# A change to a kernel

A Trainium2 kernel in raw Bass. Each change is traced through the code before it is run; then its result is given, and at the end why.

## The inputs

From the reference program:

~~~python
D_MODEL = 1024
BATCH = 1
SEQ = 256
DEPTH = 2
DEC_BATCH = 1
DEC_SEQ = 64
PAST_LEN = 256
CHUNK = 64
EPS = 1e-6
F32 = jnp.float32
D_RNN = 512
RNN_BLOCKS = 8
RNN_BLOCK = D_RNN // RNN_BLOCKS
CONV_W = 4
LRU_C = 8.0
D_POOL = 512
POOL_WINDOWS = (2, 4, 8, 16)
POOL_GROUPS = 4
POOL_GROUP = D_POOL // POOL_GROUPS
POOL_HIST = 15
N_HEADS = 8
HEAD_DIM = 64
ROT_DIM = HEAD_DIM // 4
ROPE_THETA = 500000.0
D_ATT = N_HEADS * 2 * HEAD_DIM
Q_BLOCK = 128
N_BRANCH = 3
IN_COLS = 2 * D_RNN + D_POOL + 3 * D_ATT + N_BRANCH * D_MODEL
PEER_HEADS = 8
D_KEY = 256
N_KEYS = 128
N_EXPERTS = N_KEYS * N_KEYS
PEER_TOPK = 16
PEER_BLOCK = 256
kernel_name = 'hybrid_rglru_pool_diffattn_peer_stream_step'
~~~

The reference program's inputs, by name, type and shape:

~~~text
x_prompt: float32 [1, 256, 1024]
x_sample: float32 [1, 64, 1024]
cache_k: float32 [2, 1, 256, 8, 2, 64]
cache_v: float32 [2, 1, 256, 8, 128]
state_conv: float32 [2, 1, 3, 512]
state_lru: float32 [2, 1, 512]
state_pool: float32 [2, 1, 15, 512]
norm1_g: float32 [2, 1024]
w_in: float32 [2, 1024, 7680]
conv_w: float32 [2, 4, 512]
conv_b: float32 [2, 512]
lru_wa: float32 [2, 8, 64, 64]
lru_ba: float32 [2, 512]
lru_wx: float32 [2, 8, 64, 64]
lru_bx: float32 [2, 512]
lru_L: float32 [2, 512]
pool_w: float32 [2, 4, 128, 128]
pool_scale: float32 [2, 512]
lam_q1: float32 [2, 64]
lam_k1: float32 [2, 64]
lam_q2: float32 [2, 64]
lam_k2: float32 [2, 64]
subln_g: float32 [2, 128]
proj_a: float32 [2, 512, 1024]
proj_b: float32 [2, 512, 1024]
proj_c: float32 [2, 1024, 1024]
w_out: float32 [2, 1024, 1024]
norm2_g: float32 [2, 1024]
peer_wq: float32 [2, 1024, 2048]
peer_subkeys: float32 [2, 2, 128, 128]
peer_u: float32 [2, 16384, 1024]
peer_v: float32 [2, 16384, 1024]
final_g: float32 [1024]
~~~

## The kernel

This version passes the check below. Parts that the changes do not touch are left out, as marked.

~~~python
from contextlib import ExitStack
import numpy as np
import concourse.bass as bass
from concourse import mybir
F32 = mybir.dt.float32
U32 = mybir.dt.uint32
ALU = mybir.AluOpType
ACT = mybir.ActivationFunctionType
AX_X = mybir.AxisListType.X
P = 128
DEPTH, D_MODEL, SEQ, DEC_SEQ, PAST = 2, 1024, 256, 64, 256
TOK = SEQ + DEC_SEQ
TILES = 3
TOKD = TILES * P
KC = D_MODEL // P
D_RNN = D_POOL = 512
RC = D_RNN // P
CONV_W, POOL_HIST, CHUNK = 4, 15, 64
HEADS, HD = 8, 64
# ... lines 20 to 24 left out
PH, NK, TOPK = 8, 128, 16
# ... lines 26 to 37 left out
ROW = dict(conv_state=0, pool_state=3, lru_state=18, conv_w=19, conv_b=23, lru_ba=24, lru_bx=25,
           lru_L=26, pool_scale=27)
NROW = 28
ST_CP, ST_PP, ST_CS, ST_PS, ST_LP, ST_LS = 0, 3, 18, 21, 36, 37
UNIT = 256
SLOTS = 5
# ... lines 44 to 50 stand in the diff
    + [x for h in range(PH - 2) for x in ((2, h), (1, h + 2))] + [(2, PH - 2), (2, PH - 1)]
UNITS = len(ORDER)
STEPS = [(n, g) for n, (t, _) in enumerate(ORDER) for g in range(PICKS_T[t] // GROUP)]
GROUPS = len(STEPS)
# ... lines 55 to 90 stand in the diff
    with ctx:
        def sb(name, shape, dt=F32):
            return ctx.enter_context(nc.sbuf_tensor(name, shape, dt))
        started = []
        def signal(name, per_layer, unit=1, start=0):
            s = Signal(ctx.enter_context(nc.semaphore(name)), per_layer, unit, start)
            if start:
                started.append(s)
            return s
        def landing(name, per_layer):
            return signal(name, per_layer, 16)
        def parts(name, size):
# ... lines 103 to 115 left out
            return cut
        X = sb("X", [P, TILES, D_MODEL])
# ... lines 118 to 130 stand in the diff
        SALL0 = cut(2 * PH, NK, at=0)
        HN0 = cut(D_MODEL)
# ... lines 133 to 135 left out
        CAND2 = cut(TOPK, TOPK)
        UVX = cut(ROW_UV)
# ... lines 138 to 145 stand in the diff
        RG = cut(RC, XC_W)
        IG = cut(RC, XC_W)
# ... lines 148 to 159 left out
        MT0 = cut(KC, P)
# ... lines 161 to 167 left out
        rows = cut(D_RNN, at=10672)
# ... lines 169 to 199 left out
        DG = GC[:, D_MODEL:D_MODEL + N_DG * CHUNK].rearrange("p (n c) -> p n c", n=N_DG)
# ... lines 201 to 216 left out
        IDX = sb("IDX", [P, 2, TOPK], U32)
# ... lines 218 to 226 left out
        def bank(i, a=0, b=512):
            return ps[:, i * 512 + a:i * 512 + b]
        setup = signal("setup", 0)
# ... lines 230 to 236 stand in the diff
        qkv_used = [signal(f"qkv_used{i}", HEADS // 2, start=1) for i in range(2)]
        cache_in = [landing(f"cache_in{i}", 2 * HEADS // 2) for i in range(2)]
        layer_done = signal("layer_done", 4, start=1)
# ... lines 240 to 249 left out
        nt_ev = signal("nt_ev", 2 * TILES * TURNS)
# ... lines 251 to 292 left out
        ga_ps = signal("ga_ps", GB * N_BRANCH)
# ... lines 294 to 304 stand in the diff
        mb_ev = signal("mb_ev", CHUNKS)
        mt_ready = signal("mt_ready", 1)
        xb_ps = signal("xb_ps", GB)
        xb_ev = signal("xb_ev", GB)
        x_done = signal("x_done", 2)
        wq012_in = [landing(f"wq012_in{i}", 1) for i in range(AHEAD)]
        wqh_in = landing("wqh_in", 2 * (PH - AHEAD))
        wqh_used = signal("wqh_used", 2 * (PH - AHEAD))
        pq_ps = signal("pq_ps", Q_BLOCKS)
        pq_ev = signal("pq_ev", Q_BLOCKS)
        sc_ps = signal("sc_ps", Q_BLOCKS)
        sc_ev = signal("sc_ev", Q_BLOCKS)
# ... lines 317 to 324 stand in the diff
        dg_ready = signal("dg_ready", PICKS)
        shifted = signal("shifted", 2)
# ... lines 327 to 334 stand in the diff
            def row(name, n=1):
                return rows[ROW[name]:ROW[name] + n, :]
            def diag(t, half):
                a = half * HD
                return t[a:a + HD, :, a:a + HD]
            def blocks(w, half):
                return w[l].rearrange("(c two) i j -> two i c j", two=2)[half]
# ... lines 342 to 365 left out
        small_in = landing("small_in", NSMALL)
        block = ctx.enter_context(nc.Block())
        @block.sync
        def _(sp):
            for t in range(2):
# ... lines 371 to 376 stand in the diff
                at = 0
                for k, src in enumerate(srcs):
                    c = src.shape[0] // P
                    i = sp.dma_start(W[:, slot, at:at + c, :], src.rearrange("(c p) n -> p c n", p=P))
                    at += c
                    i.then_inc(w_in_slot[slot].sem, 16)
            with sp.Fori(0, DEPTH) as l:
                def ff_unit(u):
# ... lines 385 to 399 stand in the diff
                with sp.Fori(0, HEADS // 2) as g:
                    for par in range(2):
                        h = g * 2 + par
                        sp.wait_ge(*qkv_used[par].at(l, g))
                        for part in range(3):
                            col = COL_Q + part * HEADS * HW + h * HW
                            sp.dma_start(
                                WQKV[par][:, :, part * HW:(part + 1) * HW],
                                w_in[l, :, bass.ds(col, HW)].rearrange("(c p) n -> p c n", p=P))\
# ... lines 409 to 411 left out
                            .then_inc(cache_in[par].sem, 16)
# ... lines 413 to 419 stand in the diff
                    sp.dma_start(two(W[:, slot].rearrange("p c n -> p (c n)")), src.rearrange("k p m -> p k m"))\
                        .then_inc(w_in_slot[slot].sem, 16)
                def half(i, src):
                    return sp.dma_start(WH[i].rearrange("p c n -> p (c n)"), src)
                for u in range(GB):
                    for b in range(5):
                        blocks(b, FF_USES[b] + u, merge_w[l, b, 2 * u:2 * u + 2])
                sp.wait_ge(*yt_ps.at(l, HEADS))
# ... lines 428 to 449 stand in the diff
                    half(5, query_w[l, 2 * AHEAD + n]).then_inc(wqh_in.sem, 16)
                def rest_out(u):
                    if u < 2:
                        for i in range(2 * u, 2 * u + 2):
# ... lines 454 to 476 stand in the diff
            sp.dma_start(y_sample[0], HN[2][0:DEC_SEQ, :]).then_inc(stored.sem, 16)
            sp.wait_ge(stored.sem, 3 * 16)
        @block.gpsimd
        def _(pool):
# ... lines 481 to 484 left out
            pool.memset(rows[:, :], 0.0).then_inc(setup.sem, 1)
# ... lines 486 to 501 left out
            pool.dma_start(PINV[:, :, :], pool_inv.partition_broadcast(P)).then_inc(loaded_t.sem, 16)
# ... lines 503 to 527 left out
            table = peer_uv.rearrange("l e d -> (l e) d")
            def gathers(l, n):
                t, first = ORDER[n][0], GROUP * STEPS.index((n, 0))
# ... lines 531 to 543 stand in the diff
                        rotary(l, g, par)
# ... lines 545 to 553 left out
                pool.drain().then_inc(layer_done.sem, 1)
                pool.wait_ge(*layer_done.at(l, 4))
        @block.tensor
        def _(pe):
            pe.wait_ge(setup.sem, 13)
            def norm_turn(l, n, tiles):
                for t in tiles:
                    pe.wait_ge(*hn_ready.at(l, n * TILES + t + 1))
                    for a in range(TURNS):
                        done = (n * TILES + t) * TURNS + a
                        if done >= 2:
                            pe.wait_ge(*nt_ev.at(l, done - 1))
                        for c in range(KC // TURNS):
                            i = pe.transpose(bank(TURN_BANK[n][t] + a, c * P, (c + 1) * P),
                                             HN[t][:, (a * KC // TURNS + c) * P:(a * KC // TURNS + c + 1) * P],
                                             ident[:, :])
                        i.then_inc(nt_ps.sem, 1)
            def qkv(l, h, par, tiles):
                for t in tiles:
# ... lines 573 to 584 left out
                    if t == TILES - 1:
                        pe.drain().then_inc(qkv_used[par].sem, 1)
            def gate(l, u, b):
                pe.wait_ge(*sga_ev.at(l, u * N_BRANCH + (b + 1 - N_BRANCH)))
                pe.wait_ge(*w_in_slot[b].at(l, FF_USES[b] + u + 1))
# ... lines 590 to 593 left out
                pe.drain().then_inc(w_used[b].sem, 1)
            def branches(l, u):
                pe.wait_ge(*m0_ev.at(l, u))
                pe.wait_ge(*w_in_slot[3].at(l, FF_USES[3] + u + 1))
# ... lines 598 to 601 left out
                pe.drain().then_inc(w_used[3].sem, 1)
                pe.wait_ge(*w_in_slot[4].at(l, FF_USES[4] + u + 1))
# ... lines 604 to 607 left out
                pe.drain().then_inc(w_used[4].sem, 1)
            def merged_turn(l, u):
# ... lines 610 to 614 left out
                                     ident[:, :])
# ... lines 616 to 651 stand in the diff
                    pe.wait_ge(*xb_ev.at(l, 1))
                pe.wait_ge(*w_in_slot[u % 2].at(l, BEFORE_REST[u % 2] + u // 2 + 1))
                for t in range(2):
                    for c in range(KC):
                        i = pe.matmul(two(bank(4 + u % 3, t * UNIT, (t + 1) * UNIT)), MT[:, c, t * P:(t + 1) * P],
                                      W2[u % 2][:, :, c, :], start=c == 0, stop=c == KC - 1)
                i.then_inc(xb_ps.sem, 1)
                pe.drain().then_inc(w_used[u % 2].sem, 1)
            def first_queries(l, h, k):
                if k == 0 and h >= 1:
                    pe.wait_ge(*sc_ev.at(l, h))
                if h >= AHEAD:
                    pe.wait_ge(*wqh_in.at(l, 2 * (h - AHEAD) + k + 1))
# ... lines 665 to 670 left out
                if k == 1:
                    i.then_inc(pq_ps.sem, 1)
                if h >= AHEAD:
                    pe.drain().then_inc(wqh_used.sem, 1)
# ... lines 675 to 679 left out
            def rest_queries(l, h):
                slot = h % 2
                pe.wait_ge(*sc_ev.at(l, PH + h - 1))
                pe.wait_ge(*w_in_slot[slot].at(l, BEFORE_Q[slot] + h // 2 + 1))
# ... lines 684 to 687 left out
                i.then_inc(pq_ps.sem, 1)
                pe.drain().then_inc(w_used[slot].sem, 1)
            def rest_scores(l, h):
                pe.wait_ge(*pq_ev.at(l, PH + h + 1))
# ... lines 692 to 696 left out
            def head(l, g, par, nxt):
# ... lines 698 to 751 left out
                pe.drain().then_inc(cache_free.sem, 1)
            def experts(l, s):
                t = ORDER[STEPS[s][0]][0]
                acc = ACC[t]
# ... lines 756 to 762 stand in the diff
                                for half in range(2):
                                    r = slice(half * CHUNK, (half + 1) * CHUNK)
                                    o = ((half + swap) % 2) * CHUNK
                                    n = (acc + 2 * half + d) * 512
# ... lines 767 to 774 stand in the diff
                    for k in range(2):
# ... lines 776 to 778 left out
                        for c in range(KC):
# ... lines 780 to 782 left out
                    pe.drain().then_inc(w_used[FF_SLOT[u]].sem, 1)
# ... lines 784 to 836 left out
                for u in range(GB):
                    branches(l, u)
                    if u + 1 < GB:
                        for b in range(N_BRANCH):
                            gate(l, u + 1, b)
# ... lines 842 to 858 stand in the diff
                    first_queries(l, 0, k)
# ... lines 860 to 866 stand in the diff
                    first_queries(l, 2, k)
                chunk(l, 2)
                first_scores(l, 2)
                for s in range(GROUPS):
# ... lines 871 to 876 left out
                    h = AHEAD + s // 4
                    if h < PH:
                        if s % 4 < 2:
                            first_queries(l, h, s % 4)
                        if s % 4 == 2:
# ... lines 882 to 888 stand in the diff
                        if at == 0:
                            if h == 0:
                                pe.wait_ge(*nt_ev.at(l, 2 * TILES * TURNS))
# ... lines 892 to 897 stand in the diff
        def _(act):
            act.wait_ge(setup.sem, 13)
            act.wait_ge(loaded_x.sem, 4 * 16)
            def squares(tiles):
                for t in tiles:
                    act.activation(HN[t], X[:, t, :], ACT.Square, accum_out=ss[:, t:t + 1])
                    act.drain()
                    act.activation(sd[:, t:t + 1], ss[:, t:t + 1], ACT.Sqrt, bias=eps_c[:, :], scale=1.0 / D_MODEL)\
                        .then_inc(sq_done.sem, 1)
            def turned(l, n, tiles):
                for t in tiles:
                    for a in range(TURNS):
                        act.wait_ge(*nt_ps.at(l, (n * TILES + t) * TURNS + a + 1))
                        act.activation(HT[:, a * KC // TURNS:(a + 1) * KC // TURNS, t * P:(t + 1) * P],
                                       bank(TURN_BANK[n][t] + a).rearrange("p (c k) -> p c k", k=P), ACT.Copy)\
                            .then_inc(nt_ev.sem, 1)
# ... lines 914 to 946 left out
            def weights(l, s):
                act.wait_ge(*av_ready.at(l, s + 1))
                act.activation(GV[:, :], AV[:, :], ACT.Gelu).then_inc(gv_ready.sem, 1)
# ... lines 950 to 962 stand in the diff
                        n, c = 2 * u + k, 2 * j + k
                        act.wait_ge(*ff_ps.at(l, n + 1))
                        src = bank(4 + n % 2, 0, TOK)
# ... lines 966 to 972 left out
                        act.drain().then_inc(ff_ev.sem, 1)
# ... lines 974 to 978 left out
                act.drain()
# ... lines 980 to 990 left out
                act.drain()
                for c in range(RC):
                    act.activation(DEC[:, c, :], RG[:, c, :], ACT.Exp, scale=nsp[:, c:c + 1])
                act.drain()
                for c in range(RC):
                    act.activation(RG[:, c, :], RG[:, c, :], ACT.Tanh, scale=nsp[:, c:c + 1])
                act.drain().then_inc(decay.sem, 1)
# ... lines 998 to 1014 left out
                def gates(u):
                    if u >= 2:
                        act.wait_ge(*m0_ev.at(l, u - 1))
                    for b in range(N_BRANCH):
                        act.wait_ge(*ga_ps.at(l, u * N_BRANCH + b + 1))
                        act.activation(SGA[:, u % 2, b, :], bank(b, 0, UNIT), ACT.Sigmoid).then_inc(sga_ev.sem, 1)
# ... lines 1021 to 1031 left out
                def chunk(c):
                    act.wait_ge(*cb_ps.at(l, c + 1))
                    if c >= 2:
                        act.wait_ge(*mb_ev.at(l, c - c % 2))
                    if c % 2 == 0:
                        act.activation(SG[:, 0:2, :], two(bank(4, 0, 2 * REST)), ACT.Sigmoid).then_inc(sb_ev.sem, 1)
                    else:
                        act.activation(SG[:, 2, :], bank(5, 0, REST), ACT.Sigmoid).then_inc(sb_ev.sem, 1)
                def first_queries(h):
                    act.wait_ge(*pq_ps.at(l, h + 1))
                    act.activation(QS[:, :, 0:P], two(bank(7, 0, 2 * P)), ACT.Copy).then_inc(pq_ev.sem, 1)
# ... lines 1043 to 1046 left out
                def rest_queries(h):
                    act.wait_ge(*pq_ps.at(l, PH + h + 1))
                    act.activation(QS[:, :, 0:UNIT], two(bank(4 + 2 * (h % 2))), ACT.Copy).then_inc(pq_ev.sem, 1)
                def rest_scores(h):
                    act.wait_ge(*sc_ps.at(l, PH + h + 1))
# ... lines 1052 to 1054 left out
                def shift(t):
                    act.wait_ge(*uv_free.at(l, DONE_T[t]))
# ... lines 1057 to 1061 left out
                act.wait_ge(*xa_ev.at(l, GB))
# ... lines 1063 to 1074 left out
                for s in range(GROUPS):
                    weights(l, s)
                    if s + AHEAD - 1 < CHUNKS:
                        chunk(s + AHEAD - 1)
                    h = AHEAD + s // 4
                    if h < PH:
                        if s % 4 == 2:
# ... lines 1082 to 1091 stand in the diff
                        rest_queries(h)
                    if 0 <= h < PH and at == 1:
# ... lines 1094 to 1100 left out
                    if s == BEGIN_T[1] + 1:
                        act.wait_ge(*x_done.at(l, 1))
                        squares([0])
                    if s * GROUP == DONE_T[1]:
                        shift(1)
# ... lines 1106 to 1111 stand in the diff
        @block.vector
        def _(dve):
            dve.wait_ge(setup.sem, 13)
            dve.wait_ge(loaded_x.sem, 4 * 16)
            def fence():
                dve.drain()
            def normed(l, n, t):
                dve.wait_ge(*sq_done.at(l, n * TILES + t + 1))
                dve.reciprocal(rstd[:, t:t + 1], sd[:, t:t + 1])
                fence()
                dve.wait_ge(*gain_in.at(l, n + 1))
                dve.scalar_tensor_tensor(out=HN[t], in0=X[:, t, :], scalar=rstd[:, t:t + 1],
                                         in1=G, op0=ALU.mult, op1=ALU.mult).then_inc(hn_ready.sem, 1)
            def head(l, g, par):
# ... lines 1126 to 1130 left out
                dve.drain().then_inc(kt_ev.sem, 1)
# ... lines 1132 to 1146 left out
                for t in range(TILES):
# ... lines 1148 to 1156 left out
                    dve.drain().then_inc(p_ready.sem, 1)
# ... lines 1158 to 1205 left out
            def indices(t, half):
# ... lines 1207 to 1232 left out
                dve.drain().then_inc(idx_ready.sem, 1)
            def gates(l, unit, half):
                dve.wait_ge(*gex_ready.at(l, unit + 1))
                dve.reciprocal(GRC[:, :], GSM[:, half:half + 1])
                fence()
                dve.tensor_scalar(GATE[:, :], GEX[:, half, :], GRC[:, :], None, ALU.mult)
                fence()
# ... lines 1240 to 1247 stand in the diff
                dve.wait_ge(*gv_ready.at(l, s + 1))
                a = g * GROUP
# ... lines 1250 to 1255 left out
                dve.drain().then_inc(wv_ready.sem, 1)
            def route(l, n, parts):
                t, h = ORDER[n]
                for part in parts:
                    if part == 0:
                        dve.wait_ge(*sc_ev.at(l, (PH if t else 0) + h + 1))
                        best_keys(t, h)
                    elif part == 1:
                        candidates()
                    elif part == 2:
                        best_pairs(l, n)
# ... lines 1267 to 1273 stand in the diff
                    dve.tensor_tensor(SG[:, 0:2, :], SG[:, 0:2, :], two(bank(6, 0, 2 * REST)), ALU.mult)
                    fence()
                    dve.tensor_tensor(SG[:, 0, :], SG[:, 0, :], SG[:, 1, :], ALU.add).then_inc(mb_ev.sem, 1)
                    fence()
                else:
                    dve.tensor_tensor(SG[:, 2, :], SG[:, 2, :], bank(5, REST, 2 * REST), ALU.mult)
                    fence()
                    dve.tensor_tensor(MT[:, dc, 0:REST], SG[:, 0, :], SG[:, 2, :], ALU.add).then_inc(mb_ev.sem, 1)
                    if c + 1 == CHUNKS:
                        fence()
                        dve.tensor_copy(MT[:, :, REST:2 * P], MT[:, :, P:REST]).then_inc(mt_ready.sem, 1)
            def rest_output(l, u):
                dve.wait_ge(*xb_ps.at(l, u + 1))
                x = X[:, 1:3, u * UNIT:(u + 1) * UNIT]
                dve.tensor_tensor(x, x, two(bank(4 + u % 3)), ALU.add).then_inc(xb_ev.sem, 1)
            def clear(t):
                dve.memset(ps[:, ACC[t] * 512:(ACC[t] + 4) * 512], 0.0).then_inc(acc_clear.sem, 1)
            def add_experts(l, t):
                dve.wait_ge(*uv_free.at(l, DONE_T[t]))
# ... lines 1293 to 1300 left out
                else:
# ... lines 1302 to 1310 stand in the diff
                    dve.tensor_tensor_reduce(LAMV[:, 2 * a, :], LAMV[:, 2 * a, :], LAMV[:, 2 * a + 1, :], 1.0, 0.0,
                                             ALU.mult, ALU.add, LD[:, a:a + 1])
                dve.tensor_tensor(SUBG[:, :], SUBG[:, :], LCON[:, 1:2], ALU.mult)
                dve.drain().then_inc(lam_dot.sem, 1)
# ... lines 1315 to 1326 left out
                dve.drain().then_inc(sp_in.sem, 1)
# ... lines 1328 to 1335 left out
                dve.wait_ge(*nt_ev.at(l, TILES * TURNS))
# ... lines 1337 to 1356 left out
                dve.drain().then_inc(xc_ready.sem, 1)
# ... lines 1358 to 1376 left out
                dve.drain().then_inc(d_ready.sem, 1)
# ... lines 1378 to 1384 left out
                dve.drain().then_inc(oma.sem, 1)
# ... lines 1386 to 1406 left out
                dve.drain().then_inc(so_ready.sem, 1)
# ... lines 1408 to 1416 left out
                dve.drain().then_inc(sso_ready.sem, 1)
# ... lines 1418 to 1423 left out
                dve.drain().then_inc(on_ready.sem, 1)
                for u in range(GB):
# ... lines 1426 to 1434 left out
                    dve.tensor_tensor(M0[:, u * UNIT:(u + 1) * UNIT], sg[0], sg[2], ALU.add).then_inc(m0_ev.sem, 1)
                for n in range(GB):
                    dve.wait_ge(*xa_ps.at(l, n + 1))
                    x = X[:, 0, n * UNIT:(n + 1) * UNIT]
# ... lines 1439 to 1446 stand in the diff
                    n, g = STEPS[s]
                    t = ORDER[n][0]
                    if g == 0:
                        gates(l, n, n % 2)
# ... lines 1451 to 1466 stand in the diff
                    if s * GROUP == DONE_T[1] + GROUP:
                        add_experts(l, 1)
# ... lines 1469 to 1487 stand in the diff
def constants():
    pos = np.concatenate([np.arange(SEQ), PAST + np.arange(DEC_SEQ), PAST + np.arange(DEC_SEQ)])
# ... lines 1490 to 1494 left out
    pool_inv = (1.0 / counts).astype(np.float32)
# ... lines 1496 to 1498 left out
def kernel(**inputs):
# ... lines 1500 to 1505 left out
    rows = {"peer_uv": _np.concatenate([inputs["peer_u"], inputs["peer_v"]], axis=-1)}
    def blocks(w):
        l, d, m = w.shape
# ... lines 1509 to 1514 stand in the diff
    for name, a in [(n, inputs[n]) for n in _INS] + list(constants().items()) + list(rows.items()):
        a = _np.ascontiguousarray(a)
        arrays[f"in_{name}_dram"] = a
        args.append(nc.dram_tensor(f"in_{name}_dram", a.shape, _mybir.dt.from_np(a.dtype), kind="ExternalInput").ap())
    for i, shape in enumerate(_OUTS):
        args.append(nc.dram_tensor(f"out_{i}_dram", shape, _mybir.dt.float32, kind="ExternalOutput").ap())
# ... lines 1521 to 1523 left out
~~~

## The check

Each version is built for the chip and then run in the instruction-level simulator with its race detector on. The run must end, and the outputs must be finite and agree with the reference within bounds. A version can fail by a data race, a semaphore race, a deadlock, NaN or inf, wrong values, a read of memory that it has not written, or a refusal by the build. The simulator fills memory that was never written with NaN and refuses most reads of bytes that still belong to an earlier tile.

## Change 1, to the kernel above

~~~diff
--- before.py
+++ after.py
@@ -44,7 +44,6 @@
 HB = D_RNN // UNIT
 GB = D_MODEL // UNIT
 GROUP = 4
-RING = 10
 ROW_UV = 2 * D_MODEL
 PICKS_T = (TOPK, TOPK, TOPK // 2)
 ORDER = [(0, h) for h in range(PH)] + [(1, 0), (1, 1)]\
@@ -55,36 +54,47 @@
 PICKS = GROUPS * GROUP
 DONE_T = [GROUP * (1 + max(s for s, (n, _) in enumerate(STEPS) if ORDER[n][0] == t)) for t in range(TILES)]
 BEGIN_T = [min(s for s, (n, _) in enumerate(STEPS) if ORDER[n][0] == t) for t in range(TILES)]
-RING_USES = [(PICKS - r + RING - 1) // RING for r in range(RING)]
+JOIN = [0] * 10 + [84, 160]
+SLOT_OF, PREV, NTH = [], [], []
+for _p in range(PICKS):
+    _last = [max([q for q in range(_p) if SLOT_OF[q] == r], default=r - len(JOIN)) if JOIN[r] <= _p else PICKS
+             for r in range(len(JOIN))]
+    _r = _last.index(min(_last))
+    PREV.append(max(_last[_r], -1))
+    NTH.append(SLOT_OF.count(_r))
+    SLOT_OF.append(_r)
+RING_USES = [SLOT_OF.count(r) for r in range(len(JOIN))]
 N_DG = 8
 ACC = (0, 0, 4)
 FF_UNITS = ((0, 0), (0, 1), (2, 0), (2, 1), (1, 0), (1, 1))
-FF_SLOT = (2, 0, 1, 3, 4, 2)
+FF_SLOT = (0, 2, 3, 4, 1, 0)
 FF_NTH = (0, 0, 0, 0, 0, 1)
-FF_USES = [1, 1, 2, 1, 1]
-BEFORE_OUT = [FF_USES[i] + GB for i in range(SLOTS)]
-BEFORE_REST = [BEFORE_OUT[i] + (i < GB) for i in range(SLOTS)]
+FF_USES = [2, 1, 1, 1, 1]
+BEFORE_REST = [FF_USES[i] + GB for i in range(SLOTS)]
 BEFORE_Q = [BEFORE_REST[i] + 2 for i in range(2)]
 SLOT_USES = [BEFORE_Q[i] + PH // 2 for i in range(2)] + BEFORE_REST[2:]
 CHUNKS = 2 * KC
+KEPT = 2
+BLOCK_OF = [KC - KEPT + i if i < KEPT else i - KEPT for i in range(KC)]
 REST = TOK - P
 CHUNK_W = ((0, 1, 3), (2, 4))
 AHEAD = 3
 OUT_STEP = CHUNKS - 2
-Q_STEP = OUT_STEP + GB + 3
+TURN_STEP = OUT_STEP + GB + 2
+Q_STEP = TURN_STEP + 2
 Q_BLOCKS = 2 * PH
 TURNS = 2
-TURN_BANK = ((2, 2, 2), (4, 4, 6))
+TURN_BANK = ((2, 2, 2), (2, 4, 6))
 class Signal:
     def __init__(self, sem, per_layer, unit=1, start=0):
         self.sem, self.per_layer, self.unit, self.start = sem, per_layer, unit, start
     def at(self, l, n):
         return self.sem, (l * self.per_layer + n) * self.unit + self.start
 def build(nc, x_prompt, x_sample, cache_k, cache_v, state_conv, state_lru, state_pool,
-          norm1_g, w_in, conv_w, conv_b, lru_wa, lru_ba, lru_wx, lru_bx, lru_L,
+          w_in, conv_w, conv_b, lru_wa, lru_ba, lru_wx, lru_bx, lru_L,
           pool_w, pool_scale, lam_q1, lam_k1, lam_q2, lam_k2, subln_g,
-          norm2_g, peer_subkeys,
-          final_g, rot_table, pool_inv, layer_consts, peer_uv, merge_w, out_w, query_w,
+          peer_subkeys,
+          rot_table, pool_inv, layer_consts, peer_uv, gains, merge_w, out_w, query_w,
           y_prompt, y_sample, k_prompt, v_prompt, conv_prompt, lru_prompt, pool_prompt,
           k_sample, v_sample, conv_sample, lru_sample, pool_sample):
     ctx = ExitStack()
@@ -118,13 +128,15 @@
         HT = sb("HT", [P, KC, TOKD])
         GC = sb("GC", [P, ROW_UV])
         G = GC[:, 0:D_MODEL]
+        def two(a):
+            return a.rearrange("p (k n) -> p k n", k=2)
         cut = parts("YT_SALL", 16 * TOK)
         YT = cut(16, TOK)
         SALL12 = cut(2, 2 * PH, NK, at=0)
         SHIFT = cut(D_MODEL)
         W = sb("W", [P, SLOTS, KC, UNIT])
         W2 = [W[:, i].rearrange("p c n -> p (c n)").rearrange("p (k c n) -> p k c n", k=2, c=KC) for i in range(SLOTS)]
-        WH = [W2[i // 2][:, i % 2] for i in range(6)]
+        WH = [W2[i][:, k] for i in (0, 1, 3) for k in range(2)]
         cut = parts("WQKV_E", 2 * KC * 3 * HW)
         WQKV = cut(2, KC * 3 * HW)
         WQKV = [WQKV[:, i, :].rearrange("p (c n) -> p c n", c=KC) for i in range(2)]
@@ -138,8 +150,9 @@
         cut = parts("MIX_RINGS", 8 * ROW_UV)
         MIX = cut(8, ROW_UV)
         HN = [HN0, MIX[:, 0, 0:D_MODEL], MIX[:, 0, D_MODEL:ROW_UV]]
-        UV = [MIX[:, i, :] for i in range(1, 5)] + [W[:, i].rearrange("p c n -> p (c n)") for i in (3, 4)]\
-            + [UVX] + [MIX[:, i, :] for i in (5, 6, 7)]
+        WF = [W[:, i].rearrange("p c n -> p (c n)") for i in range(SLOTS)]
+        UV = [MIX[:, i, :] for i in range(1, 5)] + [UVX] + [MIX[:, i, :] for i in (5, 6, 7)] + [WF[i] for i in (2, 4, 3, 1)]
+        OUTW = [two(x).rearrange("p k (c n) -> p k c n", c=KC) for x in (MIX[:, 1, :], MIX[:, 2, :], UVX, MIX[:, 0, :])]
         WQ012 = [MIX[:, i, :].rearrange("p (k c n) -> p k c n", k=2, c=KC) for i in (5, 6, 7)]
         XA = cut(RC, XA_W, at=0)
         XC = cut(RC, XC_W)
@@ -230,7 +243,7 @@
         loaded_x = landing("loaded_x", 0)
         loaded_t = landing("loaded_t", 0)
         gain_in = landing("gain_in", 2)
-        gain_used = signal("gain_used", 1)
+        gain_used = signal("gain_used", 2)
         w_in_slot = [landing(f"w_in_slot{i}", SLOT_USES[i]) for i in range(SLOTS)]
         w_used = [signal(f"w_used{i}", SLOT_USES[i], start=1) for i in range(SLOTS)]
         qkv_in = [landing(f"qkv_in{i}", 3 * HEADS // 2) for i in range(2)]
@@ -294,11 +307,12 @@
         sga_ev = signal("sga_ev", GB * N_BRANCH, start=N_BRANCH)
         pa_ps = signal("pa_ps", GB)
         m0_ev = signal("m0_ev", GB, start=1)
+        outw_in = [landing(f"outw_in{i}", 1) for i in range(GB)]
         mta_ps = signal("mta_ps", GB)
         mta_ev = signal("mta_ev", GB)
         xa_ps = signal("xa_ps", GB)
         xa_ev = signal("xa_ev", GB)
-        half_in = [landing(f"half_in{i}", KC) for i in range(5)]
+        half_in = [landing(f"half_in{i}", KC - KEPT) for i in range(5)]
         half_used = [signal(f"half_used{i}", KC) for i in range(5)]
         cb_ps = signal("cb_ps", CHUNKS)
         sb_ev = signal("sb_ev", CHUNKS)
@@ -317,8 +331,8 @@
         best_ready = signal("best_ready", UNITS)
         gex_ready = signal("gex_ready", UNITS)
         idx_ready = signal("idx_ready", UNITS)
-        uv_in = [landing(f"uv_in{i}", RING_USES[i]) for i in range(RING)]
-        uv_free = signal("uv_free", PICKS, start=RING)
+        uv_in = [landing(f"uv_in{i}", RING_USES[i]) for i in range(len(JOIN))]
+        uv_free = signal("uv_free", PICKS)
         av_ready = signal("av_ready", GROUPS)
         gv_ready = signal("gv_ready", GROUPS)
         wv_ready = signal("wv_ready", GROUPS)
@@ -327,8 +341,6 @@
         acc_clear = signal("acc_clear", TILES)
         y_ready = signal("y_ready", 0)
         stored = landing("stored", 0)
-        def two(a):
-            return a.rearrange("p (k n) -> p k n", k=2)
         def bcast(row):
             return row.partition_broadcast(P)
         def small_loads(l):
@@ -371,6 +383,7 @@
                 sp.dma_start(X[:, t, :], x_prompt[0, t * P:(t + 1) * P, :]).then_inc(loaded_x.sem, 16)
             sp.dma_start(X[0:CHUNK, 2, :], x_sample[0]).then_inc(loaded_x.sem, 16)
             sp.dma_start(X[CHUNK:P, 2, :], x_sample[0]).then_inc(loaded_x.sem, 16)
+            sp.dma_start(G, bcast(gains[0])).then_inc(gain_in.sem, 16)
             sp.wait_ge(setup.sem, 8)
             def unit(l, slot, n, srcs):
                 sp.wait_ge(*w_used[slot].at(l, n))
@@ -385,15 +398,14 @@
                     kind, j = FF_UNITS[u]
                     unit(l, FF_SLOT[u], FF_NTH[u],
                          [w_in[l, :, kind * D_RNN + j * UNIT:kind * D_RNN + (j + 1) * UNIT]])
-                for u in range(3):
-                    ff_unit(u)
+                ff_unit(0)
                 sp.wait_ge(*layer_done.at(l, 0))
-                sp.dma_start(G, bcast(norm1_g[l])).then_inc(gain_in.sem, 16)
+                sp.nop(nofuse=True)
                 loads = small_loads(l)
                 assert len(loads) == NSMALL
                 for dst, src in loads:
                     sp.dma_start(dst, src).then_inc(small_in.sem, 16)
-                for u in range(3, 3 * HB):
+                for u in range(1, 3 * HB):
                     ff_unit(u)
                 sp.wait_ge(*nt_ev.at(l, TILES * TURNS))
                 sp.nop(nofuse=True)
@@ -413,7 +425,9 @@
                         sp.dma_start(CV[par], cache_v[l, 0, :, h].rearrange("(t p) e -> p t e", p=P))\
                             .then_inc(cache_in[par].sem, 16)
                 sp.wait_ge(*gain_used.at(l, 1))
-                sp.dma_start(G, bcast(norm2_g[l])).then_inc(gain_in.sem, 16)
+                sp.nop(nofuse=True)
+                sp.dma_start(G, gains[bass.ds(l * 2 + 1, 1)].rearrange("a d -> (a d)").partition_broadcast(P))\
+                    .then_inc(gain_in.sem, 16)
                 def blocks(slot, n, src):
                     sp.wait_ge(*w_used[slot].at(l, n))
                     sp.nop(nofuse=True)
@@ -428,22 +442,24 @@
                 sp.nop(nofuse=True)
                 sp.wait_ge(*kv_stored.at(l, HEADS))
                 sp.nop(nofuse=True)
+                for u in range(GB):
+                    sp.dma_start(OUTW[u].rearrange("p k c n -> p k (c n)"),
+                                 out_w[l, 2 * u:2 * u + 2].rearrange("k p m -> p k m")).then_inc(outw_in[u].sem, 16)
                 for h in range(AHEAD):
                     sp.dma_start(WQ012[h].rearrange("p k c n -> p k (c n)"),
                                  query_w[l, 2 * h:2 * h + 2].rearrange("k p m -> p k m")).then_inc(wq012_in[h].sem, 16)
-                for u in range(GB):
-                    blocks(u, BEFORE_OUT[u], out_w[l, 2 * u:2 * u + 2])
                 def chunk_weights(c):
+                    dc = c // 2
                     for i in CHUNK_W[c % 2]:
-                        if c < 2:
-                            sp.wait_ge(*w_used[i // 2].at(l, BEFORE_REST[i // 2]))
+                        if dc == KEPT:
+                            sp.wait_ge(*half_used[(0, 0, 1, 1, 3)[i]].at(l, 1 + (0, 1, 0, 1, 0)[i]))
                         else:
-                            sp.wait_ge(*half_used[i].at(l, c // 2))
+                            sp.wait_ge(*half_used[i].at(l, dc))
                         sp.nop(nofuse=True)
-                        half(i, merge_w[l, i, c // 2]).then_inc(half_in[i].sem, 16)
+                        half(i, merge_w[l, i, BLOCK_OF[dc]]).then_inc(half_in[i].sem, 16)
                 def query_half(n):
                     if n == 0:
-                        sp.wait_ge(*w_used[2].at(l, BEFORE_REST[2]))
+                        sp.wait_ge(*half_used[3].at(l, KEPT))
                     else:
                         sp.wait_ge(*wqh_used.at(l, n))
                     sp.nop(nofuse=True)
@@ -454,23 +470,19 @@
                             sp.wait_ge(*half_used[i].at(l, KC))
                             sp.nop(nofuse=True)
                     blocks(u % 2, BEFORE_REST[u % 2] + u // 2, out_w[l, 2 * u:2 * u + 2])
-                for c in range(AHEAD):
-                    chunk_weights(c)
                 for s in range(4 * (PH - AHEAD)):
-                    if s + AHEAD < CHUNKS:
-                        chunk_weights(s + AHEAD)
                     if s % 4 < 2:
                         query_half(s // 4 * 2 + s % 4)
+                    if 2 * KEPT <= s + AHEAD + 1 < CHUNKS:
+                        chunk_weights(s + AHEAD + 1)
                     if 0 <= s - OUT_STEP + 1 < GB:
                         rest_out(s - OUT_STEP + 1)
                 for h in range(PH):
                     blocks(h % 2, BEFORE_Q[h % 2] + h // 2, query_w[l, 2 * h:2 * h + 2])
-                sp.wait_ge(*half_used[4].at(l, KC))
+                sp.wait_ge(*gain_used.at(l, 2))
                 sp.nop(nofuse=True)
-                sp.wait_ge(*wqh_used.at(l, 2 * (PH - AHEAD)))
-                sp.nop(nofuse=True)
-            sp.wait_ge(*layer_done.at(DEPTH, 0))
-            sp.dma_start(G, bcast(final_g)).then_inc(gain_in.sem, 16)
+                sp.dma_start(G, gains[bass.ds(l * 2 + 2, 1)].rearrange("a d -> (a d)").partition_broadcast(P))\
+                    .then_inc(gain_in.sem, 16)
             sp.wait_ge(y_ready.sem, 1)
             for t in range(2):
                 sp.dma_start(y_prompt[0, t * P:(t + 1) * P, :], HN[t]).then_inc(stored.sem, 16)
@@ -531,13 +543,23 @@
                 pool.wait_ge(*idx_ready.at(l, n + 1))
                 for j in range(PICKS_T[t]):
                     p = first + j
-                    if RING - AHEAD <= p < RING:
-                        pool.wait_ge(*pq_ps.at(l, p - (RING - AHEAD) + 1))
-                    pool.wait_ge(*uv_free.at(l, p + 1 - RING))
+                    r = SLOT_OF[p]
+                    if NTH[p] == 0:
+                        if r in (5, 6, 7):
+                            pool.wait_ge(*pq_ps.at(l, r - 4))
+                        if r in (8, 9):
+                            pool.wait_ge(*cb_ps.at(l, 2 * KEPT))
+                        if r == 10:
+                            pool.wait_ge(*half_used[4].at(l, KC))
+                            pool.nop(nofuse=True)
+                            pool.wait_ge(*wqh_used.at(l, 2 * (PH - AHEAD)))
+                        if r == 11:
+                            pool.wait_ge(*w_used[1].at(l, SLOT_USES[1]))
+                    else:
+                        pool.wait_ge(*uv_free.at(l, PREV[p] + 1))
                     pool.nop(nofuse=True)
-                    pool.indirect_dma_start(UV[p % RING], None, table,
-                                            bass.IndirectOffsetOnAxis(IDX[:, n % 2, j:j + 1], 0))\
-                        .then_inc(uv_in[p % RING].sem, 16)
+                    pool.indirect_dma_start(UV[r], None, table, bass.IndirectOffsetOnAxis(IDX[:, n % 2, j:j + 1], 0))\
+                        .then_inc(uv_in[r].sem, 16)
             with pool.Fori(0, DEPTH) as l:
                 with pool.Fori(0, HEADS // 2) as g:
                     for par in range(2):
@@ -616,36 +638,37 @@
                 i.then_inc(mta_ps.sem, 1)
             def first_output(l, n, cs):
                 for c in cs:
-                    i = pe.matmul(two(bank(n, 0, UNIT)), MT0[:, c, :], W2[n][:, :, c, :],
+                    i = pe.matmul(two(bank(n, 0, UNIT)), MT0[:, c, :], OUTW[n][:, :, c, :],
                                   start=c == 0, stop=c == KC - 1, skip_group_check=True)
                 if cs[-1] == KC - 1:
                     i.then_inc(xa_ps.sem, 1)
-                    pe.drain().then_inc(w_used[n].sem, 1)
-            def chunk(l, c):
+            def chunk(l, c, parts=(0, 1)):
                 dc = c // 2
-                if c >= 2:
-                    pe.wait_ge(*sb_ev.at(l, c - 1))
-                    pe.wait_ge(*mb_ev.at(l, c - 1))
-                def product(to, i, rows, moving):
+                def weights(i):
+                    if dc < KEPT:
+                        return W2[i][:, dc]
+                    pe.wait_ge(*half_in[i].at(l, dc - KEPT + 1))
+                    return WH[i]
+                def product(to, w, rows, moving):
                     for n, r in enumerate(rows):
-                        m = pe.matmul(to, WH[i][:, r, :], moving[:, r if moving is HT else r + off, P:TOK],
-                                      start=n == 0, stop=n == len(rows) - 1)
+                        m = pe.matmul(to, w[:, r, :], moving[:, r, P:TOK], start=n == 0, stop=n == len(rows) - 1)
                     return m
-                off = 0
-                if c % 2 == 0:
-                    for b in range(2):
-                        pe.wait_ge(*half_in[b].at(l, dc + 1))
-                        product(bank(4, b * REST, (b + 1) * REST), b, range(KC), HT).then_inc(half_used[b].sem, 1)
-                    pe.wait_ge(*half_in[3].at(l, dc + 1))
-                    product(bank(6, 0, REST), 3, range(RC), YT)
-                    product(bank(6, REST, 2 * REST), 3, range(RC, 2 * RC), YT).then_inc(half_used[3].sem, 1)
-                else:
-                    pe.wait_ge(*half_in[2].at(l, dc + 1))
-                    product(bank(5, 0, REST), 2, range(KC), HT).then_inc(half_used[2].sem, 1)
-                    pe.wait_ge(*half_in[4].at(l, dc + 1))
-                    off = 2 * RC
-                    product(bank(5, REST, 2 * REST), 4, range(HEADS), YT).then_inc(half_used[4].sem, 1)
-                pe.drain().then_inc(cb_ps.sem, 1)
+                if 0 in parts:
+                    if c >= 2:
+                        pe.wait_ge(*sb_ev.at(l, c - 1))
+                        pe.wait_ge(*mb_ev.at(l, c - 1))
+                    for b in ((0, 1), (2,))[c % 2]:
+                        product(bank((4, 4, 5)[b], (b % 2) * REST, (b % 2 + 1) * REST), weights(b), range(KC), HT)\
+                            .then_inc(half_used[b].sem, 1)
+                if 1 in parts:
+                    if c % 2 == 0:
+                        w = weights(3)
+                        product(bank(6, 0, REST), w, range(RC), YT)
+                        product(bank(6, REST, 2 * REST), w, range(RC, 2 * RC), YT).then_inc(half_used[3].sem, 1)
+                    else:
+                        product(bank(5, REST, 2 * REST), weights(4), range(HEADS), YT[:, 2 * RC:4 * RC, :])\
+                            .then_inc(half_used[4].sem, 1)
+                    pe.drain().then_inc(cb_ps.sem, 1)
             def rest_output(l, u):
                 pe.wait_ge(*mt_ready.at(l, 1))
                 if u == 3:
@@ -756,7 +779,7 @@
                 for p in range(s * GROUP, (s + 1) * GROUP, 2):
                     pe.wait_ge(*dg_ready.at(l, p + 2))
                     pe.nop(nofuse=True)
-                    pair = [(UV[(p + i) % RING][:, D_MODEL:ROW_UV], DG[:, (p + i) % N_DG, :]) for i in range(2)]
+                    pair = [(UV[SLOT_OF[p + i]][:, D_MODEL:ROW_UV], DG[:, (p + i) % N_DG, :]) for i in range(2)]
                     for a, b in ((pair[0], pair[1]),) if t < 2 else ((pair[0], pair[0]), (pair[1], pair[1])):
                         for d in range(2):
                             for swap, (v, w) in enumerate((a, b)):
@@ -767,8 +790,9 @@
                                     pe.matmul(ps[o:o + CHUNK, n:n + 512], w[r, :], v[r, d * 512:(d + 1) * 512],
                                               start=False, stop=False, skip_group_check=True)
                     pe.drain().then_inc(uv_free.sem, 2)
+            norm_turn(0, 0, range(2))
             with pe.Fori(0, DEPTH) as l:
-                norm_turn(l, 0, range(TILES))
+                norm_turn(l, 0, [2])
                 pe.wait_ge(*nt_ev.at(l, TILES * TURNS))
                 def ff(u):
                     pe.wait_ge(*w_in_slot[FF_SLOT[u]].at(l, FF_NTH[u] + 1))
@@ -842,17 +866,18 @@
                         merged_turn(l, u)
                 pe.wait_ge(*sga_ev.at(l, GB * N_BRANCH))
                 pe.wait_ge(*mta_ev.at(l, GB - 1))
-                for n in range(3):
-                    pe.wait_ge(*w_in_slot[n].at(l, BEFORE_OUT[n] + 1))
-                    if n < 2:
-                        first_output(l, n, range(KC - 2))
+                for n in range(2):
+                    pe.wait_ge(*outw_in[n].at(l, 1))
+                    first_output(l, n, range(KC - 2))
                 merged_turn(l, GB - 1)
+                pe.wait_ge(*outw_in[2].at(l, 1))
                 first_output(l, 2, range(KC - 2))
                 pe.wait_ge(*mta_ev.at(l, GB))
                 for n in range(3):
                     first_output(l, n, range(KC - 2, KC))
-                pe.wait_ge(*w_in_slot[3].at(l, BEFORE_OUT[3] + 1))
+                pe.wait_ge(*outw_in[3].at(l, 1))
                 first_output(l, 3, range(KC))
+                chunk(l, 0, [0])
                 norm_turn(l, 1, [0])
                 pe.wait_ge(*nt_ev.at(l, (TILES + 1) * TURNS))
                 for k in range(2):
@@ -860,7 +885,7 @@
                 first_scores(l, 0)
                 for k in range(2):
                     first_queries(l, 1, k)
-                chunk(l, 0)
+                chunk(l, 0, [1])
                 first_scores(l, 1)
                 chunk(l, 1)
                 for k in range(2):
@@ -882,7 +907,7 @@
                             first_scores(l, h)
                     if 0 <= s - OUT_STEP < GB:
                         rest_output(l, s - OUT_STEP)
-                    if s == OUT_STEP + GB + 1:
+                    if s == TURN_STEP:
                         norm_turn(l, 1, [1, 2])
                     h, at = divmod(s - Q_STEP, 2)
                     if 0 <= h < PH:
@@ -892,6 +917,10 @@
                             rest_queries(l, h)
                         else:
                             rest_scores(l, h)
+                    if s == GROUPS - 2:
+                        pe.wait_ge(*x_done.at(l, 2))
+                        norm_turn(l + 1, 0, [0])
+                norm_turn(l + 1, 0, [1])
                 pe.drain().then_inc(layer_done.sem, 1)
                 pe.wait_ge(*layer_done.at(l, 4))
         @block.scalar
@@ -950,13 +979,15 @@
                 act.wait_ge(*wv_ready.at(l, s + 1))
                 for j in range(GROUP):
                     p = s * GROUP + j
-                    act.wait_ge(*uv_free.at(l, p + 1 - N_DG))
+                    if p >= N_DG:
+                        act.wait_ge(*uv_free.at(l, p + 1 - N_DG))
                     act.activation(DG[:, p % N_DG, :], twins[:, 0:CHUNK], ACT.Copy, scale=WV[:, j:j + 1])\
                         .then_inc(dg_ready.sem, 1)
             squares([0, 1])
+            turned(0, 0, range(2))
             with act.Fori(0, DEPTH) as l:
                 squares([2])
-                turned(l, 0, range(TILES))
+                turned(l, 0, [2])
                 def ff(u):
                     kind, j = FF_UNITS[u]
                     for k in range(2):
@@ -1082,10 +1113,10 @@
                             first_queries(h)
                         if s % 4 == 3:
                             first_scores(h)
-                    if s == OUT_STEP + GB:
+                    if s == TURN_STEP - 1:
                         act.wait_ge(*xb_ev.at(l, GB))
                         squares([1, 2])
-                    if s == OUT_STEP + GB + 2:
+                    if s == TURN_STEP + 1:
                         turned(l, 1, [1, 2])
                     h, at = divmod(s - Q_STEP - 1, 2)
                     if 0 <= h < PH and at == 0:
@@ -1106,6 +1137,8 @@
                     if s * GROUP == DONE_T[1] + 2 * GROUP:
                         act.wait_ge(*x_done.at(l, 2))
                         squares([1])
+                    if s == GROUPS - 1:
+                        turned(l + 1, 0, range(2))
                 act.drain().then_inc(layer_done.sem, 1)
                 act.wait_ge(*layer_done.at(l, 4))
             squares([2])
@@ -1240,8 +1273,8 @@
             def dots(l, t, s):
                 for j in range(GROUP):
                     p = s * GROUP + j
-                    dve.wait_ge(*uv_in[p % RING].at(l, p // RING + 1))
-                    u = UV[p % RING][:, 0:D_MODEL]
+                    dve.wait_ge(*uv_in[SLOT_OF[p]].at(l, NTH[p] + 1))
+                    u = UV[SLOT_OF[p]][:, 0:D_MODEL]
                     dve.tensor_tensor_reduce(u, u, HN[t], 1.0, 0.0, ALU.mult, ALU.add, AV[:, j:j + 1])
                 dve.drain().then_inc(av_ready.sem, 1)
             def weigh(l, t, g, s):
@@ -1267,7 +1300,7 @@
                     else:
                         indices(t, n % 2)
             def chunk(l, c):
-                dc = c // 2
+                dc = BLOCK_OF[c // 2]
                 dve.wait_ge(*sb_ev.at(l, c + 1))
                 dve.nop(nofuse=True)
                 if c % 2 == 0:
@@ -1302,9 +1335,10 @@
                     dve.tensor_tensor(X[:, t, :], X[:, t, :], sums[0], ALU.add)
                     fence()
                     dve.tensor_tensor(X[:, t, :], X[:, t, :], sums[1], ALU.add)
+            for t in range(2):
+                normed(0, 0, t)
             with dve.Fori(0, DEPTH) as l:
-                for t in range(TILES):
-                    normed(l, 0, t)
+                normed(l, 0, 2)
                 dve.drain().then_inc(gain_used.sem, 1)
                 dve.wait_ge(*small_in.at(l, NSMALL))
                 for a in range(2):
@@ -1439,8 +1473,10 @@
                     dve.tensor_tensor(x, x, bank(n, 0, UNIT), ALU.add).then_inc(xa_ev.sem, 1)
                 fence()
                 normed(l, 1, 0)
+                route(l, 0, range(4))
+                dve.wait_ge(*nt_ev.at(l, (TILES + 1) * TURNS))
+                dve.nop(nofuse=True)
                 clear(0)
-                route(l, 0, range(4))
                 chunk(l, 0)
                 route(l, 1, range(4))
                 for s in range(GROUPS):
@@ -1451,16 +1487,21 @@
                     dots(l, t, s)
                     if s + AHEAD - 2 < CHUNKS:
                         chunk(l, s + AHEAD - 2)
-                    if 0 <= s - OUT_STEP - 1 < GB:
-                        rest_output(l, s - OUT_STEP - 1)
-                    if s == OUT_STEP + GB + 1:
+                    if 0 <= s - OUT_STEP - 2 < GB:
+                        rest_output(l, s - OUT_STEP - 2)
+                    if s == TURN_STEP:
                         normed(l, 1, 1)
                         normed(l, 1, 2)
+                        dve.drain().then_inc(gain_used.sem, 1)
+                    if s == BEGIN_T[1] + 3:
+                        normed(l + 1, 0, 0)
+                    if s == GROUPS - 1:
+                        normed(l + 1, 0, 1)
                     if s == BEGIN_T[1]:
                         add_experts(l, 0)
                         dve.drain().then_inc(x_done.sem, 1)
                         clear(1)
-                    if s == BEGIN_T[2] - 2:
+                    if s == BEGIN_T[2] - 1:
                         dve.wait_ge(*sc_ev.at(l, Q_BLOCKS))
                         dve.nop(nofuse=True)
                         clear(2)
@@ -1469,19 +1510,18 @@
                         dve.drain().then_inc(x_done.sem, 1)
                     if n + 2 < UNITS:
                         k = 4 * GROUP // PICKS_T[t]
-                        route(l, n + 2, range(g * k, (g + 1) * k))
+                        late = (0, 0, 2, 3, 4) if n + 2 == PH else range(0, 5 * k, k)
+                        route(l, n + 2, range(late[g], late[g + 1]))
                     weigh(l, t, g, s)
                 add_experts(l, 2)
                 dve.drain().then_inc(layer_done.sem, 1)
                 dve.wait_ge(*layer_done.at(l, 4))
-            for t in range(TILES):
-                normed(DEPTH, 0, t)
+            normed(DEPTH, 0, 2)
             dve.drain().then_inc(y_ready.sem, 1)
 _INS = ['x_prompt', 'x_sample', 'cache_k', 'cache_v', 'state_conv', 'state_lru', 'state_pool',
-        'norm1_g', 'w_in', 'conv_w', 'conv_b', 'lru_wa', 'lru_ba', 'lru_wx', 'lru_bx', 'lru_L',
+        'w_in', 'conv_w', 'conv_b', 'lru_wa', 'lru_ba', 'lru_wx', 'lru_bx', 'lru_L',
         'pool_w', 'pool_scale', 'lam_q1', 'lam_k1', 'lam_q2', 'lam_k2', 'subln_g',
-        'norm2_g', 'peer_subkeys',
-        'final_g']
+        'peer_subkeys']
 _OUTS = [(1, 256, 1024), (1, 64, 1024),
          (2, 1, 256, 8, 2, 64), (2, 1, 256, 8, 128), (2, 1, 3, 512), (2, 1, 512), (2, 1, 15, 512),
          (2, 1, 64, 8, 2, 64), (2, 1, 64, 8, 128), (2, 1, 3, 512), (2, 1, 512), (2, 1, 15, 512)]
@@ -1509,6 +1549,8 @@
         return w.reshape(l, d // P, P, m // P, P).transpose(0, 3, 2, 1, 4).reshape(l, m // P, P, d)
     gates = [inputs["w_in"][:, :, COL_G + b * D_MODEL:COL_G + (b + 1) * D_MODEL] for b in range(N_BRANCH)]
     proj_ab = _np.concatenate([inputs["proj_a"], inputs["proj_b"]], axis=1)
+    rows["gains"] = _np.concatenate([*(inputs[n][l:l + 1] for l in range(DEPTH) for n in ("norm1_g", "norm2_g")),
+                                     inputs["final_g"].reshape(1, D_MODEL)])
     rows["merge_w"] = _np.stack([blocks(w) for w in (*gates, proj_ab, inputs["proj_c"])], axis=1)
     rows["out_w"] = blocks(inputs["w_out"])
     rows["query_w"] = blocks(inputs["peer_wq"])
~~~

### Trace

1. Hunks in order.
 - Constants: `RING` gives way to `JOIN`, `SLOT_OF`, `PREV`, `NTH`. `FF_SLOT`, `FF_USES`, `KEPT`, `BLOCK_OF`, `TURN_STEP`, `Q_STEP` and `TURN_BANK` are new or altered.
 - Arguments: norm gains become one `gains` array of 5 rows.
 - Buffers: `two` moves up. `WH` covers W slots 0, 1, 3. `UV` has 12 entries. `OUTW` lies on MIX 1, MIX 2, UVX, MIX 0.
 - Semaphores: `gain_used` 2 per layer, new `outw_in`, `half_in` 6 per layer, `uv_free` without a start.
 - SP: gain loads, ff order, `OUTW` loads, `chunk_weights`, `query_half`, layer tail.
 - Pool: gather waits.
 - PE: `first_output`, `chunk` in two parts, early `norm_turn` of the next layer.
 - ACT: `DG` guard, early `turned`.
 - DVE: early `normed`, moved `clear`, `rest_output` and `route`.

2. Step counts. t=0 gives 8 units of 4 steps (0-31). Units 8 and 9 (t=1) take 32-39. Six pairs of 2+4 steps take 40-75, and two t=2 units take 76-79. So GROUPS=80, PICKS=320, BEGIN_T=[0,32,40], DONE_T[1]=304, OUT_STEP=14, TURN_STEP=20, Q_STEP=22.

3. Ring table. At p=0 the unused slots 0-9 have `_last` -12 to -3, and slots 10 and 11 have 320, so p=0..9 take slots 0..9 and p=10 takes slot 0 with PREV=0. At p=84 slot 10 has -2 and is chosen; at p=160 slot 11 has -1. Both get NTH=0. A reuse waits `uv_free.at(l, PREV[p] + 1)`. PE adds 2 per pair after a drain, so an odd target is met only once both picks are finished. Total per layer is 320, which agrees with `signal("uv_free", PICKS)`; the DG wait is guarded by `if p >= N_DG`. Consumers use `NTH[p] + 1` on `uv_in[SLOT_OF[p]]`. The counts agree.

4. First use of each ring slot. Slots 5-7 are MIX 5-7, which are `WQ012[0..2]`; `pq_ps.at(l, r - 4)` gives 1, 2, 3, set after those matmuls. Slots 8 and 9 are W 2 and 4, read last by chunk 3, and `cb_ps` 4 follows its drain. Slot 10 is W 3, holding `WH[4]` and `WH[5]`; both `half_used[4]` at 8 and `wqh_used` at 10 are awaited. Slot 11 is W 1: uses are ff 1, gates 4, rest outputs 2, queries 4 = 11 = SLOT_USES[1]. Slots 0-4 wait only on `idx_ready`; it follows `route`, which on DVE follows all four `xa_ps` waits, so `OUTW` in MIX 1, MIX 2 and UVX has been read.

5. Can these waits form a cycle? p=8 is needed at step 2, while chunk 3 needs DVE's chunk 1, issued at DVE step 0. p=84 (step 21) needs the last first query, due at PE step 17. p=160 (step 40) needs `rest_queries(7)` at 36. None depends on its own gather.

6. W slots. `FF_SLOT=(0,2,3,4,1,0)` gives uses [2,1,1,1,1], matching `FF_USES`. Slot 0 then has 4 gates, 2 outputs and 4 queries: 12, as `SLOT_USES[0]`. `first_output` no longer increments `w_used`, and its four loads are gone from `blocks`. Next-layer loads of ring slots 1-4 come after `layer_done.at(l, 0)`; only `ff_unit(0)` precedes it, into slot 0, which is no ring entry. The removed SP tail waits protected the old `WH[4]`/`WH[5]` in slot 2, loaded early then; slot 3 now waits for `layer_done`.

7. Kept weights. The last merge load leaves blocks 6 and 7 in each slot, and `BLOCK_OF` is [6,7,0..5]; DVE stores with the same table. At dc=2, WH[0] replaces slot 0 half 0 after `half_used[0]`≥1, WH[1] half 1 after ≥2, WH[2] and WH[3] after `half_used[1]` ≥1 and ≥2, WH[4] after `half_used[3]`≥1; the query half waits `half_used[3]`≥2. Each names the branch that owned those bytes. For dc=3, `half_used[i]`≥3 means the dc=2 read ended. `half_in` counts dc-KEPT+1, six in all.
 SP order: at s=0 the query half needs chunk 2, which PE issues before its step loop; chunk 4's weights follow. At s=1 the wait is on `first_queries(3, 0)`, printed with `s % 4 < 2`. At s=16, `rest_out(3)` waits for `rest_output(1)`, PE step 15. No cycle. The line placing PE chunks inside the step loop is left out.

8. `OUTW` placement. SP writes it after `yt_ps` of all heads and `kv_stored`. Is MIX 0-2 or UVX still live then? The definitions after `IG` and the state stores are left out, so this cannot be fully closed. `WQ012` already fills MIX 5-7 at the same point; MIX 3 and 4 are left alone. The later overwrite of MIX 0 by `squares([1, 2])` follows `xb_ev` at 4, which DVE raises after all `xa_ps`.

9. Gains. Loads per layer are 2 plus one at the start: `gains[0]`, then rows 2l+1 and 2l+2. `normed(l+1,0,·)` waits `gain_in` 2l+3, exactly that third load; the final one waits 5 of 5. `gain_used` rises after `normed(l,0,2)` and `normed(l,1,2)`, before each overwrite of G. DG begins at column 1024, so it is untouched. DVE at step 35 needs SP past its last query block, which waits for `rest_queries(5)`, PE step 32, fed by `rest_scores(4)` at 31. DVE has finished step 34, so no cycle appears.

10. Early norm. `x_done` 1 comes at DVE step 32, `squares([0])` at ACT 33, `normed` at 35: X tile 0 is final and HN0 has no more t=0 dots. Tile 1: `add_experts` at 77, squares at 78, `normed` at 79. `sq_done` and `hn_ready` keep the order 0,1,2,0,1,2. PE at 78 writes banks 2 and 3 after `x_done` 2, so the t=1 sums in banks 0-3 are read; t=2 accumulates in 4-7. At ACT 79 `turned` waits for PE's tile 1 after the loop, which needs only `normed` before DVE's `weigh` of 79 and ACT's own first evacuations. HT tiles 0-1 have no later reader that layer: the last rest query is at 36. The next layer's tile 2 is normalised after `layer_done`.

11. PSUM. `chunk(l, 0, [0])` writes bank 4 while `TURN_BANK[1][0]` is now 2, so the transposes use 2 and 3. `clear(0)` waits `nt_ev` 8 before zeroing banks 0-3. The PSUM rule in the Trainium skill makes a zero seed safe under `start=False` whatever the written bits. At step 20, transposes in banks 4-7 follow `hn_ready`, hence `xb_ev` at 4 and ACT's evacuation of bank 7 at step 19. `clear(2)` at 39 waits all `sc_ev`, whose last scores leave PE at 37.

12. Route delay. For unit 8, `late=(0,0,2,3,4)`: parts 0 and 1 run at step 25, when `rest_scores(0)` from PE 23 and ACT 24 is due; all four parts still run. For t=2 units, range(0,10,2) covers parts 0-3 in two steps.

13. Host arguments: the `rows` order is peer_uv, gains, merge_w, out_w, query_w, matching `build`; the stacked gains follow norm1, norm2 per layer, then final.

14. Weighing. No printed line yields a fault. The riskiest new access is the early `OUTW` write to MIX 0-2 and UVX, held by `yt_ps` and `kv_stored` with some aliases unseen. On its far side the `xa_ps` chain closes it. The forecast is a pass, with a data race there as the residual risk.

Verdict before the run: it passes the check (chance of passing: 77 in 100).

### Result

The version passed the check. It also gave the right result on a Trainium2 chip.

## Why change 1 passed

A near version deadlocked:

~~~text
DeadlockException: Deadlock detected!
simulate(): machine quiescent with 5 timeline(s) still parked — deadlock:
  Core 0: ACT waits for DVE, DVE waits for ACT.
  The program has branches, so an instruction said to be still to come may never run.
  Core 0: ACT is stuck at I-9231 (RegisterAlu, just before kernel.py:984): wv_ready (Sem232) is 38 and must be >= 39. DVE I-10826 (Drain, just before kernel.py:1278) adds 1 on each pass of its loop, and DVE is stuck in that loop at I-12162; 79 more instructions would add to it.
[cut]
~~~

From that version to this one:

~~~diff
--- before.py
+++ after.py
@@ -1502,5 +1502,5 @@
                         dve.drain().then_inc(x_done.sem, 1)
                         clear(1)
-                    if s == BEGIN_T[2] - 2:
+                    if s == BEGIN_T[2] - 1:
                         dve.wait_ge(*sc_ev.at(l, Q_BLOCKS))
                         dve.nop(nofuse=True)
~~~

The tightest place is `clear(2)`, which DVE issues only after `dve.wait_ge(*sc_ev.at(l, Q_BLOCKS))`, that is 16, and before the same step's `weigh`. The change moves `Q_STEP` from 14+4+3=21 to 20+2=22. PE's last `rest_scores` then falls at step 37. ACT's part is one step behind by `divmod(s - Q_STEP - 1, 2)`: its `rest_scores(7)` under `at == 1` falls at 22+1+15=38, after `weights(l, 38)`, which waits for `wv_ready` 39.

With the clear at `BEGIN_T[2] - 2`=38, ACT in step 38 waits for DVE's `weigh` of step 38, and DVE stands before that `weigh`, waiting for the `sc_ev` that ACT has yet to add. The message fits: `wv_ready` is 38 and must be 39, with ACT and DVE waiting for each other. That DVE's stuck wait is the `sc_ev` one is likely; the printed part does not name it.

`BEGIN_T[2] - 1`=39 lets ACT finish step 38 on DVE's `weigh` of step 38. Before the change the clear at 38 was safe because ACT's last scores came at 37. The rule comes from the code: each engine runs its own stream in order, so a wait must not precede the increment its producer needs first.

The trace in hindsight. The forecast was right, but step 11 closed the deciding wait on half its chain: it stops at "whose last scores leave PE at 37". `sc_ev` follows ACT's `rest_scores(7)` at step 38, after `weights(l, 38)`, so 39 is the earliest safe step and 38 would hang. Step 12 did count the ACT step for unit 8.

Step 9 is false in "fed by `rest_scores(4)` at 31": `sc_ev.at(l, PH + h - 1)` for h=5 is 12, met by head 3's scores, ACT step 30. Step 10 is too narrow in "needs only": PE turns tile 1 after its last `experts`, whose `dg_ready` 320 comes from ACT's `weights(l, 79)` and so needs DVE's `weigh` of 79 as well. ACT issues `weights(l, 79)` before `turned`. No cycle follows from any of these.

Steps 7 and 8 rested on left-out lines; the pass settles for the simulator the `OUTW` aliasing in MIX 0-2 and UVX. The chip run gave the right result as well.

To carry over. When a change delays a pipeline by a step, recount every wait placed at a fixed step through the engine that adds to the semaphore, including what that engine must wait for earlier in the same step, and not only through the engine that starts the work.
